# A change to a kernel

A Trainium2 kernel in raw Bass. Each change is traced through the code before it is run; then its result is given, and at the end why.

## The inputs

From the reference program:

~~~python
D_MODEL = 1024
BATCH = 1
SEQ = 256
DEPTH = 2
HEAD_DIM = 64
N_HEADS = D_MODEL // HEAD_DIM
N_KV_GROUPS = 2
HEADS_PER_GROUP = N_HEADS // N_KV_GROUPS
KV_DIM = N_KV_GROUPS * HEAD_DIM
CMP_BLOCK = 32
CMP_STRIDE = 16
CMP_HIDDEN = 256
SEL_BLOCK = 64
N_SELECT = 16
WINDOW = 512
Q_BLOCK = 128
SEL_FORCE = 100.0
ROPE_THETA = 10000.0
SCALE = HEAD_DIM ** -0.5
LRU_WIDTH = D_MODEL
LRU_HEADS = 16
LRU_BLOCK = LRU_WIDTH // LRU_HEADS
LRU_C = 8.0
CONV_WIDTH = 4
SSM_INNER = D_MODEL
SSM_HEAD_DIM = 64
SSM_HEADS = SSM_INNER // SSM_HEAD_DIM
SSM_GROUPS = 2
SSM_STATE = 128
SSM_CHUNK = 128
SSM_CONV_DIM = SSM_INNER + 2 * SSM_GROUPS * SSM_STATE
PEER_HEADS = 8
PEER_KEYS = 128
PEER_EXPERTS = PEER_KEYS * PEER_KEYS
PEER_QUERY_DIM = 256
PEER_HALF = PEER_QUERY_DIM // 2
PEER_TOPK = 16
PEER_CHUNK = 128
N_BRANCH = 3
IN_COLS = sum(IN_SIZES)
EPS = 1e-6
NEG = -1e30
kernel_name = 'hybrid_nsa_rglru_ssd_peer'
~~~

The reference program's inputs, by name, type and shape:

~~~text
x: float32 [1, 256, 1024]
positions: int32 [1, 256]
mix_norm_g: float32 [2, 1024]
w_in: float32 [2, 1024, 9536]
q_norm_g: float32 [2, 64]
k_norm_g: float32 [2, 64]
cmp_pe_k: float32 [2, 32, 64]
cmp_pe_v: float32 [2, 32, 64]
cmp_k_w1: float32 [2, 2048, 256]
cmp_k_w2: float32 [2, 256, 64]
cmp_v_w1: float32 [2, 2048, 256]
cmp_v_w2: float32 [2, 256, 64]
lru_conv_w: float32 [2, 4, 1024]
lru_conv_b: float32 [2, 1024]
lru_w_r: float32 [2, 16, 64, 64]
lru_b_r: float32 [2, 1024]
lru_w_i: float32 [2, 16, 64, 64]
lru_b_i: float32 [2, 1024]
lru_lambda: float32 [2, 1024]
ssm_conv_w: float32 [2, 4, 1536]
ssm_conv_b: float32 [2, 1536]
ssm_dt_bias: float32 [2, 16]
ssm_a_log: float32 [2, 16]
ssm_d: float32 [2, 16]
ssm_norm_g: float32 [2, 1024]
w_branch: float32 [2, 3, 1024, 1024]
w_out: float32 [2, 1024, 1024]
ffn_norm_g: float32 [2, 1024]
peer_w_q: float32 [2, 1024, 2048]
peer_sub_keys: float32 [2, 8, 2, 128, 128]
peer_u: float32 [2, 16384, 1024]
peer_v: float32 [2, 16384, 1024]
~~~

## The kernel

This version passes the check below. Parts that the changes do not touch are left out, as marked.

~~~python
from contextlib import ExitStack
import numpy as np
import concourse.bass as bass
from concourse import mybir
ALU = mybir.AluOpType
ACT = mybir.ActivationFunctionType
F32 = mybir.dt.float32
I32 = mybir.dt.int32
U32 = mybir.dt.uint32
F32R = mybir.dt.float32r
AX = mybir.AxisListType.X
P = 128
D = 1024
S = 256
L = 2
NT = S // P
KT = D // P
DH = 64
G = 2
NP = 8
NCMP = 15
CROWS = 31
EPS = 1e-6
SCALE = DH ** -0.5
NEG = -1e30
HALF = DH // 2
FX = 12
CONV = 4
PAD = CONV - 1
SH = 16
PH = 8
TOPK = 16
NKEY = 128
KV0, KV1, Q0, LX0, W1K, W1V, XBC0, LG0, MG0, Z0 = 0, 1, 2, 4, 6, 7, 8, 11, 13, 19
BR0, OUT0, PQ0 = 21, 27, 29
GROUPS = 33
PIECES = 2 * GROUPS
WCOL = 2048
RING = 4
HIS = 3
FIRST = 2
UNSPLIT = range(2 * W1K, 2 * XBC0)
HALF_LRU = 4
SHARED = range(2 * BR0, 2 * BR0 + 11)
KV_COLS = 832
VC, VS, VW, GATE, DTC = 384, 512, 640, 768, 816
_vec = {}
_at = 0
for _name, _n in (("conv_w", 32), ("conv_b", 8), ("b_r", 8), ("b_i", 8), ("lam", 8),
                  ("xconv_w", 48), ("xconv_b", 12), ("ssm_g", 8), ("pe", 32)):
    _vec[_name] = (_at, _at + _n)
    _at += _n
VEC = _at
LRU_W = 2 * KT * P
W2 = 2 * 2 * DH
SMALL = VEC + LRU_W + W2
ROW_DTB, ROW_ALOG, ROW_D, ROW_QG, ROW_KG, ROWS = 0, 16, 32, 48, 112, 176
C_ID, C_UP, C_STRICT, C_CAUSAL, C_CMPB, C_CMPM, C_INV, C_IOTA, CONSTS = (
    0, 128, 256, 384, 640, 672, 704, 736, 864)
TWO_PI = 2 * np.pi
PI_A = 6.28125
PI_B = float(np.float32(np.float32(round((TWO_PI - PI_A) * 2 ** 21)) / 2 ** 21))
PI_C = float(TWO_PI - PI_A - PI_B)
ROUND = 1.5 * 2 ** 23
SIN_MAX = 3.1415925
STEPS = PH * TOPK
# ... lines 67 to 73 stand in the diff
    "adt_upper": 8, "attended": 16, "attended_split": 1, "attended_taken": 4, "branch_hi": 2, "branch_taken": 12,
    "candidates": 5, "cb": 1, "cb_masked": 1, "cb_times_decay": 8, "choiceT_taken": 2, "choice_turned": 2,
    "cmp_blocks": 4, "cmp_exp": 2, "cmp_gelu": 1, "cmp_hiddenT_taken": 1, "cmp_hidden_turned": 1, "cmp_kT_taken": 1,
    "cmp_k_normed": 1, "cmp_k_root": 1, "cmp_k_squares": 1, "cmp_k_turned": 1, "cmp_masked": 4, "cmp_out": 1,
    "cmp_probs": 2, "cmp_scores": 2, "coefficients": 16, "decay": 8, "exp_a": 1, "expert_gated": 31, "expert_gelu": 64,
    "expert_softmax_exp": 2, "expert_unit_multiplied": 256, "expert_weight_hi": 256, "expert_weight_lo_dve": 128,
    "expert_weight_lo_pool": 128, "expert_weights_loaded_0": 1024, "expert_weights_loaded_1": 1024,
    "expert_weights_loaded_2": 1024, "expert_weights_loaded_3": 1024, "experts_chosen": 1, "ffn_row_loaded": 16,
    "first_weights_loaded_0": 16, "first_weights_loaded_1": 16, "gatedT_taken": 4, "gated_normed": 4, "gated_root": 4,
    "gated_split": 1, "gated_turned": 4, "gated_y": 4, "gates_sigmoid": 1, "gates_spread": 64, "gates_taken_act": 64,
    "gates_taken_dve": 64, "hT_high": 4, "hT_taken": 4, "h_normed": 4, "h_root": 2, "h_turned": 4, "k_root": 2,
    "k_squares": 2, "k_turned_by_position": 2, "key_scores": 8, "key_scores_taken": 8, "kvT_taken": 2, "kv_turned": 2,
    "lru_conv": 2, "lru_exp": 2, "lru_gate_multiplied": 8, "lru_gated": 1, "lru_gelu": 1, "lru_half_done": 2,
    "lru_log_a": 2, "lru_one_minus_a2": 2, "lru_root": 2, "lru_split": 1, "merge_sigmoid": 3, "merged_split": 1,
    "norm_gain_loaded": 16, "norm_root": 2, "one_hots": 64, "one_hots_weighted_act": 64, "one_hots_weighted_pool": 64,
    "out_first_tokens": 3, "pads_zero": 2, "probsT_taken_act": 32, "probsT_taken_dve": 8, "probs_hi": 64,
    "probs_lo": 64, "probs_scaled": 16, "probs_turned": 16, "qT_taken": 4, "q_root": 2, "q_squares": 2, "q_turned": 4,
    "q_turned_by_position": 2, "row_exp": 16, "row_max": 16, "rows_loaded": 16, "scores": 16, "scores_taken": 32,
    "segsum": 8, "small_loaded": 16, "softplus_exp": 1, "softplus_in": 1, "ssd_sums": 1, "ssd_y": 8, "ssd_y_taken": 4,
    "ssm_conv": 1, "ssm_silu": 1, "state": 2, "state_taken": 2, "subkeys_loaded": 16, "unit_multiplied": 66,
    "unit_taken": 60, "values_first_tokens": 1, "weight_hi": 62, "weight_lo_dve": 56, "weight_lo_pool": 6,
    "weights_loaded_0": 256, "weights_loaded_1": 256, "weights_loaded_2": 256, "weights_loaded_3": 256, "xT_high": 4,
    "xT_taken": 4, "x_ffn": 4, "x_mixed": 4, "x_normed": 4, "x_times_dt": 2, "x_turned": 4, "xs_turned": 5, "y_off": 2,
    "z_silu": 1,
}
def constants():
    c = np.zeros((P, CONSTS), np.float32)
    k, j = np.arange(P)[:, None], np.arange(P)[None, :]
    c[:, C_ID:C_ID + P] = k == j
    c[:, C_UP:C_UP + P] = k <= j
    c[:, C_STRICT:C_STRICT + P] = k > j
    c[:, C_CAUSAL + P:C_CAUSAL + 2 * P] = np.where(j > k, NEG, 0)
    for t in range(NT):
        end = 16 * np.arange(NCMP)[None, :] + 31
        ok = end <= k + t * P
        c[:, C_CMPB + 16 * t:C_CMPB + 16 * t + NCMP] = np.where(ok, 0, NEG)
        c[:, C_CMPM + 16 * t:C_CMPM + 16 * t + NCMP] = ok
    c[:, C_INV:C_INV + HALF] = np.float32(10000.0) ** (-np.arange(HALF, dtype=np.float32) / HALF)
    c[:, C_IOTA:C_IOTA + NKEY] = np.arange(NKEY)
    return c
class Chain:
    def __init__(self, eng, sem):
        self.eng, self.sem, self.n = eng, sem, 0
    def add(self, ins):
        ins.then_inc(self.sem, 1)
        self.n += 1
    def settle(self):
        self.eng.wait_ge(self.sem, self.n)
    def link(self, ins):
        self.add(ins)
        self.settle()
def over(ap, n):
    return ap.unsqueeze(2).to_broadcast([ap.shape[0], ap.shape[1], n])
def times(ap, n):
    return ap.unsqueeze(1).to_broadcast([ap.shape[0], n, ap.shape[1]])
def trunk(nc, x_in, pos_tok, pos_row, const, wstream, small, rows, mix_row, ffn_row, subkeys, xstream, out):
    V, A, PE, PO = nc.vector, nc.scalar, nc.tensor, nc.gpsimd
    with ExitStack() as ctx:
        def sb(name, shape, dt=F32, where=ctx):
            return where.enter_context(nc.sbuf_tensor(name, shape, dt))
        def sem(name):
            return ctx.enter_context(nc.semaphore(name))
        bank = [ctx.enter_context(nc.psum_tensor(f"bank{i}", [P, 512], F32)) for i in range(8)]
        cst = sb("cst", [P, CONSTS])
        ident = cst[:, C_ID:C_ID + P]
        upper = cst[:, C_UP:C_UP + P]
        strict = cst[:, C_STRICT:C_STRICT + P]
        x = sb("x", [P, NT, D])
        featH, featL = sb("featH", [P, KT, S], F32R), sb("featL", [P, KT, S], F32R)
        rope_c = sb("rope_c", [P, NT, DH])
        rope_s = sb("rope_s", [P, NT, DH])
        reset_log = sb("reset_log", [P, S])
        eps = sb("eps", [P, 1])
        st = sb("st", [P, 64])
        layer_at = nc.sbuf_base
        s_in = sem("inputs_loaded")
        s_setup, s_cst, s_xin = sem("setup"), sem("constants_loaded"), [sem(f"x_loaded_{t}") for t in range(NT)]
        s_gain, s_fh, s_fhh = sem("norm_gain_loaded"), sem("xT_high"), sem("hT_high")
        s_first = [sem(f"first_weights_loaded_{u}") for u in range(FIRST)]
        s_outh, s_vsum = sem("out_first_tokens"), sem("values_first_tokens")
# ... lines 154 to 199 left out
        s_chosen, s_gt, s_gttk = sem("experts_chosen"), sem("choice_turned"), sem("choiceT_taken")
        s_xl = [sem(f"expert_weights_loaded_{i}") for i in range(XR)]
        s_xhi, s_xlo_pool, s_xlo_dve = sem("expert_weight_hi"), sem("expert_weight_lo_pool"), sem("expert_weight_lo_dve")
        s_xu, s_uev, s_gated = sem("expert_unit_multiplied"), sem("expert_gelu"), sem("expert_gated")
        s_hot, s_wp, s_wa = sem("one_hots"), sem("one_hots_weighted_pool"), sem("one_hots_weighted_act")
        s_gates = sem("gates_spread")
        s_gev_v, s_gev_a = sem("gates_taken_dve"), sem("gates_taken_act")
# ... lines 207 to 210 left out
        def layer_programs(layer):
# ... lines 212 to 215 left out
            def past(s):
                return layer * PER_LAYER[s.name]
# ... lines 218 to 242 left out
            def split_hi(act, u):
# ... lines 244 to 249 left out
                A.activation(hi, w, ACT.Copy).then_inc(s_hi, 1)
# ... lines 251 to 292 left out
            with mix:
# ... lines 294 to 340 left out
                with mid:
# ... lines 342 to 689 left out
                    def mixer_scalar(act):
# ... lines 691 to 693 left out
                        for t in range(NT):
# ... lines 695 to 699 left out
                            A.activation(st[:, 2 + t:3 + t], st[:, t:t + 1], ACT.Sqrt, bias=eps[:], scale=1 / D).then_inc(s_ssq, 1)
                            if layer == 0:
                                split_hi(act, t)
                            for h in range(2):
                                act.wait_ge(s_nt, past(s_nt) + 2 * t + h + 1)
                                A.activation(featH[:, 4 * h:4 * h + 4, t * P:(t + 1) * P],
                                             bank[4 + 2 * t + h][:].rearrange("p (f s) -> p f s", f=4), ACT.Copy).then_inc(s_fh, 1)
# ... lines 707 to 710 left out
                        def take(u, dst, cols=256):
                            act.wait_ge(s_proj, past(s_proj) + u + 1)
                            A.activation(dst, bank_of(place(u))[:, 0:2 * cols].rearrange("p (f s) -> p f s", f=2),
                                         ACT.Copy).then_inc(s_evac, 1)
# ... lines 715 to 732 left out
                        for n in range(4):
                            take(2 * Q0 + n, tok_q[:, :, 256 * n:256 * (n + 1)])
                            next_hi(2 * Q0 + n)
                            if n == 0:
                                for t in range(NT):
                                    act.wait_ge(s_kr, past(s_kr) + t + 1)
                                    A.activation(st[:, 8 + 6 * t:14 + 6 * t], st[:, 8 + 6 * t:14 + 6 * t], ACT.Sqrt,
                                                 scale=1 / DH).then_inc(s_krt, 1)
# ... lines 741 to 746 left out
                        for n in range(3):
                            take(LX + n, lxT[:, 2 * n:2 * n + 2, PAD:])
                            if n == 0:
                                next_hi(LX + n)
                                for t in range(NT):
                                    act.wait_ge(s_qr, past(s_qr) + t + 1)
                                    A.activation(st[:, 20 + 16 * t:36 + 16 * t], st[:, 20 + 16 * t:36 + 16 * t], ACT.Sqrt,
                                                 scale=1 / DH).then_inc(s_qrt, 1)
                        for t in range(NT):
                            act.wait_ge(s_kvt, past(s_kvt) + t + 1)
                            for j, c in enumerate((0, 3)):
                                for g in range(G):
                                    src = bank[4 + t][g * DH:(g + 1) * DH, c * P:(c + 1) * P]
                                    A.activation(cT[0:DH, j, g, t * P:(t + 1) * P], src, ACT.Copy)
                                    if t == 0:
                                        A.activation(cT[DH:P, j, g, 0:P - 1], src[:, 1:P], ACT.Copy)
                                    else:
                                        A.activation(cT[DH:P, j, g, P - 1:S - 1], src, ACT.Copy)
                            A.activation(kT[:, :, t * P:(t + 1) * P],
                                         bank[4 + t][:, P:3 * P].rearrange("p (b s) -> p b s", b=2),
                                         ACT.Copy).then_inc(s_kvtev, 1)
# ... lines 768 to 775 left out
                        A.activation(chT[:], bank[7][:, 0:4 * CROWS].rearrange("p (j c) -> p j c", j=4), ACT.Copy).then_inc(s_chtev, 1)
                        filler(XBC + 1)
                        act.wait_ge(s_cksq, past(s_cksq) + 1)
                        A.activation(kst[:, 0:2], kst[:, 0:2], ACT.Sqrt, scale=1 / DH).then_inc(s_ckrt, 1)
                        filler(XBC + 2)
                        act.wait_ge(s_ckt, past(s_ckt) + 1)
                        A.activation(kcmpT[:], bank[7][:, 0:NCMP], ACT.Copy).then_inc(s_cktev, 1)
# ... lines 783 to 791 left out
                        def take_turned(n):
# ... lines 793 to 795 left out
                            A.activation(pTk[0][:, n % 2, :], bank[4][:], ACT.Copy).then_inc(s_ptev_a, 1)
                            A.activation(pcT[:, n % 2, :], bank[7][0:NCMP, 0:2 * P], ACT.Copy).then_inc(s_ptev_a, 1)
# ... lines 798 to 810 left out
                        def lru_exp(half):
                            act.wait_ge(s_la, past(s_la) + half + 1)
                            A.activation(lru_a[:], gate_r[:], ACT.Exp, scale=-1.0)
                            A.activation(a_sq[:], gate_r[:], ACT.Exp, scale=-2.0)
# ... lines 815 to 818 left out
                        def take_xs(n):
                            c, h = n // 2, n % 2
                            act.wait_ge(s_xt, past(s_xt) + n + 1)
                            A.activation(xs_tok[:, c, h * 512:(h + 1) * 512], bank_of(XS + n)[:], ACT.Copy).then_inc(s_evac, 1)
# ... lines 823 to 827 left out
                        for n in range(1, len(units) + 1):
# ... lines 829 to 842 left out
                            else:
# ... lines 844 to 846 left out
                                A.activation(b_tok[:], bank_of(BTOK)[:, 0:2 * P].rearrange("p (g n) -> p g n", g=G), ACT.Copy
# ... lines 848 to 874 left out
                        A.activation(yaH[:], yaT, ACT.Copy).then_inc(s_y0, 1)
                        take_z(0)
                        for g in range(G):
                            act.wait_ge(s_s0, past(s_s0) + g + 1)
                            A.activation(s0[:, g, :], bank[4 + g][:], ACT.Copy).then_inc(s_s0ev, 1)
# ... lines 880 to 887 left out
                        A.activation(lgH[:], lgT[:], ACT.Copy).then_inc(s_y0, 1)
# ... lines 889 to 898 left out
                        for n in range(4):
# ... lines 900 to 903 left out
                            A.activation(st[:, 12 + n:13 + n], st[:, 8 + n:9 + n], ACT.Sqrt, bias=eps[:],
                                         scale=2 / D).then_inc(s_zrt, 1)
# ... lines 906 to 1367 left out
            late_at = layer_at + EXPERT_SMALL + 4 * EARLY * S
            key_at = layer_at + EXPERT_SMALL + 4 * NKEY * S - 4 * NT * 16 * P
            s_key = alias("s_key", [P, NT, 16, P], F32, offset=key_at)
            xr_hi = alias("xr_hi", [P, XR, D], F32R, offset=layer_at)
            xr = alias("xr", [P, XR, D], F32, offset=layer_at + 4 * XR * D)
            xr_lo = alias("xr_lo", [P, XR, D], F32R, offset=layer_at + 4 * XR * D)
            assert (PIECES - 4) % RING == 2 and 2 * XR * D == RING * WCOL
            def x_load(sp, m):
                if m >= XR:
                    sp.wait_ge(s_xu, past(s_xu) + m - XR + 1)
                else:
                    sp.wait_ge(s_proj, past(s_proj) + PIECES - 4 + m // 2 + 1)
                sp.dma_start(xr[:, m % XR], xstream[layer * (2 * NKEY) + m]).then_inc(s_xl[m % XR], 16)
            def x_hi(act, m):
                if m >= 2 * NKEY:
                    return
                act.wait_ge(s_xl[m % XR], past(s_xl[m % XR]) + 16 * (m // XR + 1))
                if m >= XR:
                    act.wait_ge(s_xu, past(s_xu) + m - XR + 1)
                A.activation(xr_hi[:, m % XR], xr[:, m % XR], ACT.Copy).then_inc(s_xhi, 1)
            def x_lo(eng, m):
                eng.wait_ge(s_xhi, past(s_xhi) + m + 1)
                (PO if m < NKEY else V).tensor_tensor(
                    xr_lo[:, m % XR], xr[:, m % XR], xr_hi[:, m % XR].bitcast(F32), ALU.subtract
                ).then_inc(s_xlo_pool if m < NKEY else s_xlo_dve, 1)
            ffn = ExitStack()
            with ffn:
# ... lines 1395 to 1398 left out
                with ExitStack() as tmp:
# ... lines 1400 to 1402 left out
                    def ffn_sync(sp):
# ... lines 1404 to 1410 left out
                        for m in range(XR):
                            x_load(sp, m)
                    def ffn_scalar(act):
                        split_hi(act, OU + 3)
                        A.activation(st[:, 62:63], eps[:], ACT.Sqrt)
                        for t in range(NT):
                            act.wait_ge(s_xout, past(s_xout) + 2 * t + 2)
                            ach.link(A.activation(sq[:], x[:, t, :], ACT.Square, accum_out=st[:, t:t + 1]))
                            A.activation(st[:, 2 + t:3 + t], st[:, t:t + 1], ACT.Sqrt, bias=eps[:], scale=1 / D).then_inc(s_hrt, 1)
                            if t == 0:
                                split_hi(act, QU)
                            for h in range(2):
                                act.wait_ge(s_ht, past(s_ht) + 2 * t + h + 1)
                                A.activation(featH[:, 4 * h:4 * h + 4, t * P:(t + 1) * P],
                                             bank[4 + 2 * t + h][:].rearrange("p (f s) -> p f s", f=4), ACT.Copy).then_inc(s_fhh, 1)
                            split_hi(act, QU + 1 + t)
                        for n in range(8):
                            act.wait_ge(s_proj, past(s_proj) + QU + n + 1)
                            A.activation(qpT[:, 2 * n:2 * n + 2, :],
                                         bank[(QU + n) % 4][:].rearrange("p (f s) -> p f s", f=2), ACT.Copy).then_inc(s_evac, 1)
                            split_hi(act, QU + n + HIS)
                        for n in range(8):
                            act.wait_ge(s_ps, past(s_ps) + n + 1)
                            A.activation(s_key[:, n // 4, 4 * (n % 4):4 * (n % 4) + 4, :],
                                         bank[4 + n % 2][:].rearrange("p (f s) -> p f s", f=4), ACT.Copy).then_inc(s_psev, 1)
                        act.wait_ge(s_proj, past(s_proj) + PIECES)
                        for m in range(XR - 1):
                            x_hi(act, m)
                    def ffn_gpsimd(pool):
                        for m in range(XR - 1):
                            x_lo(pool, m)
# ... lines 1442 to 1510 left out
                                               subk[:, hx, :], start=True, stop=True)
                            mm.then_inc(s_ps, 1)
            wide.close()
            with ExitStack() as tmp:
                sb("expert_pieces", [P, 2 * XR * D], F32, tmp)
                pair_at = nc.sbuf_base
                sb("third_hot", [P, 2, 2, S], F32, tmp)
                p_hi = alias("p_hi", [P, 2, 2, S], F32R, offset=pair_at)
                hot = sb("hot", [P, 2, 2, GB, P], F32, tmp)
                choice = sb("choice", [P, 3, S], F32, tmp)
                acts_at = nc.sbuf_base
                assert acts_at + 4 * EARLY * S == late_at
                acts = sb("acts", [P, NKEY, S], F32, tmp)
                QUARTER = NKEY // 4
                acts_lo = [alias(f"acts_lo_{q}", [P, QUARTER, S], F32R, offset=acts_at + 4 * q * QUARTER * S)
                           for q in range(4)]
                free_at = [late_at]
                def early_sb(name, shape, dt=F32):
                    t = alias(name, [P] + shape, dt, offset=free_at[0])
                    free_at[0] += 4 * int(np.prod(shape))
                    assert free_at[0] <= key_at
                    return t
                cand = early_sb("cand", [PH, 256])
                top_v, top_iu, top_i = early_sb("top_v", [16, TOPK]), early_sb("top_iu", [16, TOPK], U32), early_sb("top_i", [16, TOPK])
                cut = early_sb("cut", [256])
                best, pos = early_sb("best", [PH, TOPK]), early_sb("pos", [PH, TOPK], U32)
                part, partf = early_sb("part", [STEPS], U32), early_sb("partf", [STEPS])
                sel = early_sb("sel", [NT, 3, STEPS])
                gs = early_sb("gs", [NT, 2, PH])
                GT = S // GB
                GBANKS = 3
                IOTA_BANK = 3
                UBANKS = 4
                LAG = 3
                VU = NKEY
                LATE_PAIRS = (NKEY - EARLY) // 2
                AFTER = 4
                MIXED = NKEY - EARLY - AFTER
                LATE_FROM = LATE_PAIRS - AFTER // 2
                hot3 = alias("hot3", [P, 2, GB, P], F32, offset=pair_at)
                def hots(g):
                    return (hot[:, 0], hot[:, 1], hot3[:])[g % 3]
                def gelu_step(q):
                    return 2 * q + 5
                def spread_before(q):
                    return gelu_step(q) - LAG + 1 if q < LATE_FROM else GT
                def multiplied(g):
                    return sum(spread_before(q) <= g for q in range(LATE_PAIRS))
                def spread(g, c):
                    return (acts[:, c, GB * g:GB * (g + 1)],
                            bank[g % GBANKS][:].rearrange("p (s i) -> p i s", s=GB)[:, c, :])
                def pslot(r):
                    return r % 2
                def ubank(m):
                    return bank[IOTA_BANK + 1 + (m // 2) % UBANKS]
                def gate_rows(t):
                    return sel[:, t, 2, :].rearrange("p (h k) -> p h k", h=PH)
                def expert_sync(sp):
                    for m in range(XR, 2 * NKEY):
                        x_load(sp, m)
                        if layer + 1 < L:
                            if m == VU + 72:
                                programs[layer + 1]["gains"](sp)
                                programs[layer + 1]["vectors"](sp)
                            elif m in (VU + 92, VU + 98):
                                programs[layer + 1]["load_first"](sp, (m - VU - 92) // 6)
                def expert_tensor(pe):
                    def u_unit(m):
                        b = ubank(m)[:, (m % 2) * S:(m % 2 + 1) * S]
                        r = m // 2 - UBANKS
                        if r >= 0 and m % 2 == 0:
                            pe.wait_ge(s_uev, past(s_uev) + r + 1)
                            if r >= EARLY // 2:
                                pe.wait_ge(s_gated, past(s_gated) + r - EARLY // 2 + 1)
                        pe.wait_ge(s_xlo_pool, past(s_xlo_pool) + m + 1)
                        w = [a[:, m % XR].rearrange("p (k c) -> p k c", k=KT) for a in (xr_hi, xr_lo)]
                        for k in range(KT):
                            mm = three_passes(b, [a[:, k, :] for a in w], [a[:, k, :] for a in feat],
                                              k == 0, k == KT - 1)
                        mm.then_inc(s_xu, 1)
# ... lines 1591 to 1597 stand in the diff
                                    tr = PE.transpose(bank[t][:, j * P:(j + 1) * P], sel[:, t, j, :], ident)
                                tr.then_inc(s_gt, 1)
                    for g in range(GT):
                        if g >= GBANKS:
                            pe.wait_ge(s_gev_a, past(s_gev_a) + g - GBANKS + 1)
                            pe.wait_ge(s_gev_v, past(s_gev_v) + g - GBANKS + 1)
                        else:
                            pe.wait_ge(s_gttk, past(s_gttk) + NT)
                        pe.wait_ge(s_wp, past(s_wp) + g + 1)
                        pe.wait_ge(s_wa, past(s_wa) + g + 1)
                        for j in range(GB):
                            mm = PE.matmul(bank[g % GBANKS][:, j * P:(j + 1) * P], hots(g)[:, 0, j, :], hots(g)[:, 1, j, :],
                                           start=True, stop=True)
                        mm.then_inc(s_gates, 1)
                        if g < MIXED:
                            u_unit(EARLY + g)
                    for m in range(EARLY + MIXED, NKEY):
                        u_unit(m)
                    pe.wait_ge(s_gev_v, past(s_gev_v) + GT)
                    pe.wait_ge(s_gev_a, past(s_gev_a) + GT)
                    def value(i, t):
                        pe.wait_ge(s_plo, past(s_plo) + i // 2 + 1)
                        pe.wait_ge(s_xlo_dve, past(s_xlo_dve) + i + 1)
                        m = VU + i
                        ph = p_hi[:, pslot(i // 2), i % 2, t * P:(t + 1) * P]
                        pl = acts_lo[i // QUARTER][:, i % QUARTER, t * P:(t + 1) * P]
                        for p, w, first_one, last in ((ph, xr_hi, True, False), (ph, xr_lo, False, False), (pl, xr_hi, False, True)):
                            for h in range(2):
                                mm = PE.matmul(bank[2 * t + h][:], p, w[:, m % XR, h * 512:(h + 1) * 512],
                                               start=first_one and i == 0, stop=last and i == NKEY - 1)
                        return mm
                    for i in range(NKEY - TAIL):
                        value(i, 0)
                        value(i, 1).then_inc(s_xu, 1)
                    for i in range(NKEY - TAIL, NKEY):
                        mm = value(i, 0)
                    mm.then_inc(s_vsum, 1)
                    for i in range(NKEY - TAIL, NKEY):
                        value(i, 1).then_inc(s_xu, 1)
                def expert_scalar(act):
                    def pair(m):
                        return ubank(m)[:].rearrange("p (i s) -> p i s", i=2)
                    def activations(m):
                        act.wait_ge(s_xu, past(s_xu) + m + 1)
                        A.activation(acts[:, m - 1:m + 1, :], pair(m), ACT.Gelu_apprx_tanh).then_inc(s_uev, 1)
                    def late_activations(q):
                        m = EARLY + 2 * q + 1
                        n = GB * spread_before(q)
                        act.wait_ge(s_xu, past(s_xu) + m + 1)
                        last = A.activation(pair(m)[:, :, 0:n], pair(m)[:, :, 0:n], ACT.Gelu_apprx_tanh)
# ... lines 1648 to 1671 stand in the diff
                            A.activation(a, b, ACT.Copy).then_inc(s_gev_a, 1)
                        for q in range(LATE_FROM):
                            if gelu_step(q) == g:
                                late_activations(q)
                    def p_hi_pair(r):
                        if r < NKEY // 2:
                            if r >= 2:
                                act.wait_ge(s_xu, past(s_xu) + VU + 2 * (r - 2) + 2)
# ... lines 1680 to 1694 stand in the diff
                            programs[layer + 1]["split_hi"](act, (i - 100) // 6)
                    if layer + 1 < L:
                        A.activation(st[:, 62:63], eps[:], ACT.Sqrt)
# ... lines 1698 to 1711 stand in the diff
                        c = cut[:, 0:P]
                        dch.link(V.max(top_v[:, hx, 0:8], s))
                        dch.add(V.max_index(top_iu[:, hx, 0:8], top_v[:, hx, 0:8], s))
                        dch.link(V.match_replace(c, top_v[:, hx, 0:8], s, -3e38))
                        dch.link(V.max(top_v[:, hx, 8:16], c))
                        dch.add(V.max_index(top_iu[:, hx, 8:16], top_v[:, hx, 8:16], c))
                    def candidates():
                        dch.settle()
                        dch.add(V.tensor_copy(top_i[:], top_iu[:]))
                        tv = top_v[:].rearrange("p (h x) k -> p h x k", x=2)
                        dch.add(V.tensor_tensor(cand[:].rearrange("p h (a b) -> p h a b", a=TOPK),
                                                tv[:, :, 0, :].unsqueeze(3).to_broadcast([P, PH, TOPK, TOPK]),
                                                tv[:, :, 1, :].unsqueeze(2).to_broadcast([P, PH, TOPK, TOPK]), ALU.add))
                        dch.settle()
                    def pair_top(h):
                        s = cand[:, h, :]
                        dch.link(V.max(best[:, h, 0:8], s))
                        dch.add(V.max_index(pos[:, h, 0:8], best[:, h, 0:8], s))
                        dch.link(V.match_replace(cut[:], best[:, h, 0:8], s, -3e38))
                        dch.link(V.max(best[:, h, 8:16], cut[:]))
                        dch.add(V.max_index(pos[:, h, 8:16], best[:, h, 8:16], cut[:]))
                    def chosen(t):
                        dch.settle()
                        V.tensor_tensor(gate_rows(t), best[:], over(best[:, :, 0], TOPK), ALU.subtract).then_inc(s_cand, 1)
                        pf = pos[:].rearrange("p h k -> p (h k)")
                        ti = top_i[:].rearrange("p (h x) k -> p h x k", x=2)
                        for half in range(2):
                            dch.link(V.tensor_scalar(part[:], pf, (4, 15)[half], None,
                                                     (ALU.logical_shift_right, ALU.bitwise_and)[half]))
                            dch.link(V.tensor_copy(partf[:], part[:]))
                            for c in range(PH // 2):
                                place = bank[c % GBANKS][:].rearrange("p (r m) -> p r m", m=16)
                                rows = slice(2 * c * TOPK, 2 * (c + 1) * TOPK)
                                dch.link(V.tensor_tensor(place, over(partf[:, rows], 16), times(iota[:, 0:16], 2 * TOPK),
                                                         ALU.is_equal))
                                heads = place.rearrange("p (h k) m -> p h k m", h=2)
                                dch.link(V.tensor_tensor(heads, heads, ti[:, 2 * c:2 * c + 2, half, :].unsqueeze(2).to_broadcast(
                                    [P, 2, TOPK, 16]), ALU.mult))
                                dch.add(V.tensor_reduce(sel[:, t, half, rows], place, AX, ALU.add))
                    iota = bank[IOTA_BANK][:, 0:NKEY]
                    dve.wait_ge(s_psev, past(s_psev) + 4)
                    dch.add(V.tensor_copy(iota, cst[:, C_IOTA:C_IOTA + NKEY]))
                    for t in range(NT):
                        dve.wait_ge(s_psev, past(s_psev) + 4 * (t + 1))
                        for hx in range(16):
                            key_top(t, hx)
                        candidates()
                        for h in range(PH):
                            pair_top(h)
                        chosen(t)
                    dve.sem_inc(s_cand, 1)
                    for t in range(NT):
                        dve.wait_ge(s_gexp, past(s_gexp) + t + 1)
                        dch.link(V.tensor_reduce(gs[:, t, 0, :], gate_rows(t), AX, ALU.add))
                        dch.link(V.reciprocal(gs[:, t, 1, :], gs[:, t, 0, :]))
                        dch.link(V.tensor_tensor(gate_rows(t), gate_rows(t), over(gs[:, t, 1, :], TOPK), ALU.mult))
                    dve.sem_inc(s_chosen, 1)
                    for t in range(NT):
                        dve.wait_ge(s_gt, past(s_gt) + t + 1)
                        V.tensor_copy(choice[:, :, t * P:(t + 1) * P],
                                      bank[t][:, 0:3 * P].rearrange("p (j s) -> p j s", j=3)).then_inc(s_gttk, 1)
                    dve.wait_ge(s_gttk, past(s_gttk) + NT)
                    def gated(q):
                        n = GB * spread_before(q)
                        m = EARLY + 2 * q
                        dve.wait_ge(s_uev, past(s_uev) + EARLY // 2 + q + 1)
                        dve.wait_ge(s_gev_a, past(s_gev_a) + spread_before(q))
                        a = acts[:, m:m + 2, 0:n]
                        V.tensor_tensor(a, a, ubank(m)[:].rearrange("p (i s) -> p i s", i=2)[:, :, 0:n], ALU.mult
                                        ).then_inc(s_gated, 1)
                    for g in range(GT + LAG):
                        if g < GT:
                            if g >= 3:
                                dve.wait_ge(s_gates, past(s_gates) + g - 2)
                            V.tensor_tensor(hots(g), iota.unsqueeze(1).unsqueeze(1).to_broadcast([P, 2, GB, NKEY]),
                                            choice[:, 0:2, GB * g:GB * (g + 1)].unsqueeze(3).to_broadcast([P, 2, GB, NKEY]),
                                            ALU.is_equal).then_inc(s_hot, 1)
                        if g >= LAG:
                            dve.wait_ge(s_gates, past(s_gates) + g - LAG + 1)
                            dve.wait_ge(s_uev, past(s_uev) + EARLY // 2 + multiplied(g - LAG))
                            a, b = spread(g - LAG, slice(0, EARLY + 2 * multiplied(g - LAG)))
                            V.tensor_tensor(a, a, b, ALU.mult).then_inc(s_gev_v, 1)
                        for q in range(LATE_FROM):
                            if gelu_step(q) + 1 == g:
                                gated(q)
                    dve.wait_ge(s_gev_a, past(s_gev_a) + GT)
                    dve.wait_ge(s_gev_v, past(s_gev_v) + GT)
                    def p_lo_pair(r):
                        if r < NKEY // 2:
                            dve.wait_ge(s_phi, past(s_phi) + r + 1)
# ... lines 1802 to 1815 stand in the diff
                        if layer + 1 < L and i in (103, 109):
                            programs[layer + 1]["split_lo"](dve, (i - 103) // 6)
                def add_sums(dve, t):
                    if t == 0:
                        dve.wait_ge(s_vsum, past(s_vsum) + 1)
                    else:
                        dve.wait_ge(s_xu, past(s_xu) + 2 * NKEY)
                    for h in range(2):
                        xv = x[:, t, h * 512:(h + 1) * 512]
                        V.tensor_tensor(xv, xv, bank[2 * t + h][:], ALU.add).then_inc(s_xffn, 1)
            programs.append({
                "sync": (mixer_sync, ffn_sync, expert_sync), "tensor": (mixer_tensor, ffn_tensor, expert_tensor),
                "scalar": (mixer_scalar, ffn_scalar, expert_scalar), "gpsimd": (mixer_gpsimd, ffn_gpsimd, expert_gpsimd),
                "vector": (mixer_vector, ffn_vector, expert_vector), "gains": gains, "vectors": vectors,
                "load_first": load_first, "split_hi": split_hi, "split_lo": split_lo, "add_sums": add_sums,
            })
        for layer in range(L):
            layer_programs(layer)
        with nc.Block(no_gpsimd_drain=True) as block:
            @block.sync
            def _(sp):
                for p in programs:
                    for stage in p["sync"]:
                        stage(sp)
                for t in range(NT):
                    sp.wait_ge(s_xffn, L * PER_LAYER["x_ffn"] - 2 * NT + 2 * (t + 1))
                    sp.dma_start(out[t * P:(t + 1) * P, :], x[:, t, :]).then_inc(s_store, 16)
                sp.wait_ge(s_store, 16 * NT)
            @block.tensor
            def _(pe):
                for p in programs:
                    for stage in p["tensor"]:
                        stage(pe)
            @block.scalar
            def _(act):
                for p in programs:
                    for stage in p["scalar"]:
                        stage(act)
            @block.gpsimd
            def _(pool):
                for p in programs:
                    for stage in p["gpsimd"]:
                        stage(pool)
            @block.vector
            def _(dve):
                for p in programs:
                    for stage in p["vector"]:
                        stage(dve)
                for t in range(NT):
                    programs[L - 1]["add_sums"](dve, t)
def _tiles(w):
    k, n = w.shape
    return w.reshape(k // P, P, n).transpose(1, 0, 2).reshape(P, -1)
def _vectors(v):
    return v.reshape(-1, P).T
def _layout(a):
    heads = [g * NP + i for i in range(NP) for g in range(G)]
    q_cols = np.concatenate([np.arange(h * DH, (h + 1) * DH) for h in heads])
    gate_cols = np.concatenate([np.arange(3 * h, 3 * h + 3) for h in heads])
    kv = 1024 + np.arange(768).reshape(6, 128)
    ag = 1792 + gate_cols
    lx, lg, z = 1840, 2864, 3888
    xbc, dt, mg = 4912, 6448, 6464
    stream = np.zeros((L, PIECES, P, WCOL), np.float32)
    small = np.zeros((L, P, SMALL), np.float32)
    rows = np.zeros((L, ROWS), np.float32)
    for l in range(L):
        w = a["w_in"][l]
        def put(g, cols):
            for h in range(2):
                c = cols[:, 256 * h:256 * (h + 1)]
                stream[l, 2 * g + h].reshape(P, KT, 256)[:, :, 0:c.shape[1]] = _tiles(c).reshape(P, KT, -1)
        put(KV0, w[:, np.concatenate([kv[0], kv[2], kv[4], kv[1]])])
        put(KV1, w[:, np.concatenate([kv[3], kv[5], ag, dt + np.arange(SH)])])
        for g in range(2):
            put(Q0 + g, w[:, q_cols[512 * g:512 * (g + 1)]])
            put(LX0 + g, w[:, lx + 512 * g:lx + 512 * (g + 1)])
            put(LG0 + g, w[:, lg + 512 * g:lg + 512 * (g + 1)])
            put(Z0 + g, w[:, z + 512 * g:z + 512 * (g + 1)])
            put(OUT0 + g, a["w_out"][l][:, 512 * g:512 * (g + 1)])
# ... lines 1896 to 1926 left out
    xs = np.empty((L, 2 * NKEY, P, D), np.float32)
    xs[:, :NKEY] = a["peer_u"].reshape(L, NKEY, NKEY, KT, P).transpose(0, 2, 4, 3, 1).reshape(L, NKEY, P, D)
    xs[:, NKEY:] = a["peer_v"].reshape(L, NKEY, NKEY, D).transpose(0, 2, 1, 3)
    return {
        "x": a["x"].reshape(S, D), "pos_tok": a["positions"].reshape(NT, P).T, "pos_row": a["positions"].reshape(S),
        "const": constants(), "wstream": stream.reshape(L * PIECES, P, WCOL), "small": small, "rows": rows,
        "mix_row": a["mix_norm_g"], "ffn_row": a["ffn_norm_g"], "subkeys": sk, "xstream": xs.reshape(L * 2 * NKEY, P, D),
# ... lines 1934 to 1947 left out
~~~

## The check

Each version is built for the chip and then run in the instruction-level simulator with its race detector on. The run must end, and the outputs must be finite and agree with the reference within bounds. A version can fail by a data race, a semaphore race, a deadlock, NaN or inf, wrong values, a read of memory that it has not written, or a refusal by the build. The simulator fills memory that was never written with NaN and refuses most reads of bytes that still belong to an earlier tile.

## Change 1, to the kernel above

~~~diff
--- before.py
+++ after.py
@@ -67,7 +67,7 @@
 RESET_LOG = 1e4
 XR = 4
 TAIL = 3
-EARLY = 66
+EARLY = 62
 GB = 4
 EXPERT_SMALL = 4 * (2 * XR * D + 2 * 512 + 2 * 2 * GB * P + 3 * S)
 PER_LAYER = {
@@ -1591,7 +1591,7 @@
                     pe.wait_ge(s_psev, past(s_psev) + 8)
                     for m in range(EARLY):
                         u_unit(m)
-                        if m == EARLY - 5:
+                        if m == EARLY - 7:
                             pe.wait_ge(s_chosen, past(s_chosen) + 1)
                             for t in range(NT):
                                 for j in range(3):
@@ -1648,24 +1648,28 @@
                         if n < S:
                             last = A.activation(acts[:, m - 1:m + 1, n:S], pair(m)[:, :, n:S], ACT.Gelu_apprx_tanh)
                         last.then_inc(s_uev, 1)
+                    def weighted(g):
+                        act.wait_ge(s_hot, past(s_hot) + g + 1)
+                        h1, s = hots(g)[:, 0, GB - 1, :], GB * g + GB - 1
+                        A.activation(h1, h1, ACT.Copy, scale=choice[:, 2, s:s + 1]).then_inc(s_wa, 1)
                     for m in range(EARLY):
-                        if m + XR - 1 < EARLY:
+                        if m == EARLY - 2:
+                            act.wait_ge(s_gttk, past(s_gttk) + NT)
+                            for h in range(3):
+                                weighted(h)
+                        if m + XR - 1 < EARLY + 2:
                             x_hi(act, m + XR - 1)
                         if m % 2:
                             activations(m)
-                        if m == EARLY - 7:
+                        if m == EARLY - 13:
                             act.wait_ge(s_cand, past(s_cand) + 2 + NT + 1)
                             for t in range(NT):
                                 A.activation(gate_rows(t), gate_rows(t), ACT.Exp).then_inc(s_gexp, 1)
                     for g in range(GT + LAG):
-                        if EARLY + g < NKEY:
+                        if g >= 2 and EARLY + g < NKEY:
                             x_hi(act, EARLY + g)
-                        if g == 0:
-                            act.wait_ge(s_gttk, past(s_gttk) + NT)
-                        if g < GT:
-                            act.wait_ge(s_hot, past(s_hot) + g + 1)
-                            h1, s = hots(g)[:, 0, GB - 1, :], GB * g + GB - 1
-                            A.activation(h1, h1, ACT.Copy, scale=choice[:, 2, s:s + 1]).then_inc(s_wa, 1)
+                        if 3 <= g < GT:
+                            weighted(g)
                         if g >= LAG:
                             act.wait_ge(s_gev_v, past(s_gev_v) + g - LAG + 1)
                             a, b = spread(g - LAG, slice(EARLY + 2 * multiplied(g - LAG), NKEY))
@@ -1680,15 +1684,16 @@
                             if r == EARLY // 2:
                                 act.wait_ge(s_gated, past(s_gated) + LATE_PAIRS)
                             A.activation(p_hi[:, pslot(r)], acts[:, 2 * r:2 * r + 2, :], ACT.Copy).then_inc(s_phi, 1)
+                    act.wait_ge(s_gev_v, past(s_gev_v) + GT)
+                    act.wait_ge(s_gev_a, past(s_gev_a) + GT)
+                    for r in range(2):
+                        p_hi_pair(r)
                     x_hi(act, VU)
                     for q in range(LATE_FROM, LATE_PAIRS):
                         late_activations(q)
                         x_hi(act, VU + q - LATE_FROM + 1)
-                    act.wait_ge(s_gev_v, past(s_gev_v) + GT)
-                    act.wait_ge(s_gev_a, past(s_gev_a) + GT)
-                    p_hi_pair(0)
                     for i in range(NKEY):
-                        if i % 2 == 0:
+                        if i and i % 2 == 0:
                             p_hi_pair(i // 2 + 1)
                         x_hi(act, VU + i + XR - 1)
                         if layer + 1 < L and i in (100, 106):
@@ -1698,14 +1703,13 @@
                 def expert_gpsimd(pool):
                     for m in range(XR - 1, EARLY):
                         x_lo(pool, m)
+                    pool.wait_ge(s_gttk, past(s_gttk) + NT)
                     for g in range(GT):
-                        if EARLY + g < NKEY:
-                            x_lo(pool, EARLY + g)
-                        if g == 0:
-                            pool.wait_ge(s_gttk, past(s_gttk) + NT)
                         pool.wait_ge(s_hot, past(s_hot) + g + 1)
                         h1, n = hots(g)[:, 0, 0:GB - 1, :], GB - 1
                         PO.tensor_tensor(h1, h1, over(choice[:, 2, GB * g:GB * g + n], P), ALU.mult).then_inc(s_wp, 1)
+                        if EARLY + g < NKEY:
+                            x_lo(pool, EARLY + g)
                 def expert_vector(dve):
                     def key_top(t, hx):
                         s = s_key[:, t, hx, :]
@@ -1802,14 +1806,15 @@
                             i = 2 * r % QUARTER
                             V.tensor_tensor(acts_lo[2 * r // QUARTER][:, i:i + 2, :], acts[:, 2 * r:2 * r + 2, :],
                                             p_hi[:, pslot(r)].bitcast(F32), ALU.subtract).then_inc(s_plo, 1)
+                    for r in range(2):
+                        p_lo_pair(r)
                     x_lo(dve, VU)
                     for q in range(LATE_FROM, LATE_PAIRS):
                         gated(q)
                         x_lo(dve, VU + q - LATE_FROM + 1)
-                    p_lo_pair(0)
                     dve.wait_ge(s_gated, past(s_gated) + LATE_PAIRS)
                     for i in range(NKEY):
-                        if i % 2 == 0:
+                        if i and i % 2 == 0:
                             p_lo_pair(i // 2 + 1)
                         if i + XR - 1 < NKEY:
                             x_lo(dve, VU + i + XR - 1)
~~~

### Trace

**Step 1. The hunks in order.**
- `EARLY = 66` becomes 62. This moves `late_at`, `LATE_PAIRS`, `MIXED`, `LATE_FROM` and every unit index built on them.
- PE: the `s_chosen` wait and the transposes into `bank[0]`, `bank[1]` move to `m == EARLY - 7`.
- ACT: `weighted(g)` is factored out. Groups 0 to 2 run at `m == EARLY - 2`, after `s_gttk`. The early `x_hi` bound grows to `EARLY + 2`, the Exp moves to `EARLY - 13`, and the later loop does `x_hi` from g = 2 and `weighted` from g = 3.
- ACT tail: the waits on `s_gev_v`/`s_gev_a` and `p_hi_pair(0)`, `p_hi_pair(1)` come before `x_hi(VU)`.
- Pool: `s_gttk` is waited before the loop, and `x_lo(EARLY + g)` now follows the one-hot multiply.
- DVE tail: `p_lo_pair(0)`, `p_lo_pair(1)` come before `x_lo(VU)`.

**Step 2. The derived numbers.** GT = 256/4 = 64. LATE_PAIRS = (128 − 62)/2 = 33 (was 31), MIXED = 128 − 62 − 4 = 62 (was 58), LATE_FROM = 33 − 2 = 31 (was 29). The last in-loop gelu is q = 30 at `gelu_step` = 65, and its `gated` comes at g = 66. The ACT and DVE loops run g = 0..66, so both are reached. `spread_before(30)` = 63, so n = 252 < 256. These fit.

**Step 3. Memory moved by EARLY.** `acts_at + 4 * EARLY * S == late_at` still holds, as both sides use EARLY. `late_at` falls by 4 · 4 · 256 = 4096 bytes while `key_at` is fixed, so the small buffers gain room. Could `activations(m)` overwrite `sel`? It writes columns 0 to 61 only, and `sel` begins beyond column 62. Late columns are first written by the ACT copy at g = 3, after `s_gttk`, which follows the transposes that read `sel`. No overlap.

**Step 4. The moved Exp and transposes.** ACT runs Exp at m = 49, after `activations(49)`, which needs `s_xu` 50. PE runs units 0 to 55, then waits `s_chosen`. Unit 55 needs `x_hi(55)`, issued at ACT m = 52, which does not depend on the transposes. DVE gets `s_gexp`, posts `s_chosen`, PE transposes, and DVE posts `s_gttk`. ACT needs the result first at m = 57, where `x_hi(60)` waits for `s_xu` 57. There is no cycle.

**Step 5. The early weighting.** At m = 60 ACT waits `s_gttk`, then `s_hot` 1, 2, 3. DVE writes hots 0 to 2 without a `s_gates` wait, so these arrive. ACT scales row GB − 1 and Pool rows 0 to 2, which are disjoint. Then `x_hi(63)` waits `s_xu` 60, and PE can finish unit 59. `x_hi(62)` came at m = 59. The later ACT loop starts with `x_hi(64)` at g = 2. Its last is g = 65, `x_hi(127)`. All high halves 0 to 127 are produced in order, provided the units feeding them complete.

**Step 6. The Pool loop, first trips.** After `x_lo(61)` and `s_gttk`, g = 0 multiplies rows and does `x_lo(62)`, whose `s_xhi` 63 was posted at ACT m = 59. At g = 1 comes `x_lo(63)`; at g = 2, `x_lo(64)`, with `x_hi(64)` needing `s_xu` 61. PE at g = 0 needs `s_wp` 1 and `s_wa` 1, both available, then unit 62. The start is free of a cycle.

**Step 7. A middle trip.** At PE g = 12, unit 74 needs `s_xlo_pool` 75, from Pool g = 12. ACT `x_hi(74)` at g = 12 waits `s_xu` 71, which is unit 70 from PE g = 8. The bank reuse needs gelu q = 2, done at ACT g = 9. This holds.

**Step 8. The Pool loop, last trips.** The loop is `for g in range(GT)`, so g ends at 63. `if EARLY + g < NKEY` allows up to 127, but 62 + 63 = 125. With EARLY = 66 the guard stopped at g = 61 with unit 127, so the loop covered everything. Now the last is `x_lo(125)`. Are units 126 and 127 done elsewhere? `ffn_gpsimd` does 0 to 2, the first loop 3 to 61, this loop 62 to 125: 126 increments of `s_xlo_pool` in layer 0. The whole of `expert_gpsimd` is visible, ending at `def expert_vector`. DVE calls of `x_lo` begin at VU = 128 and increment `s_xlo_dve`. Units 126 and 127 have no low half.

**Step 9. Who waits for them.** PE, after its g loop, runs `for m in range(EARLY + MIXED, NKEY)`, which is 124 to 127. `u_unit(126)` does `pe.wait_ge(s_xlo_pool, past(s_xlo_pool) + m + 1)`, which is 127 in layer 0. The semaphore holds 126. Could Pool's layer 1 work supply the rest? Its next `x_lo(0)` first waits `s_xhi` at 256 + 1. ACT is still in layer 0: `late_activations(32)` waits `s_xu` 128, and PE has posted only 126. ACT therefore cannot reach layer 1's `x_hi`, and no increment can come. DVE stops at `gated(32)`, which waits `s_uev` 64.

**Step 10. The remaining places.** `p_hi_pair(0)` and `p_hi_pair(1)` overwrite bytes shared with `hot3`. The wait on `s_gev_v` 64 follows all gate matmuls, so that reuse is ordered. `p_lo_pair(0)` waits `s_phi` 1, already posted before `x_hi(VU)`. `"expert_gated": 31` is unchanged while `gated` now runs 33 times, so layer 1's `s_gated` waits pass two counts early. For the PE bank reuse, its `s_gev_v` wait still covers the read: at g = 12 it needs DVE's multiply 9, issued after `gated(2)`. ScalarE and VectorE queues are strict FIFO per the Trainium skill's PSUM page. Layer 1's `s_gated` waits are not reached in any case.

**Step 11. Weighing.** The missing two Pool trips are certain on every schedule and strike in layer 0, before the stale count in layer 1 can matter. The forecast is a hang, with PE waiting at `u_unit(126)` for a 127th `s_xlo_pool` increment that no engine can issue.

Verdict before the run: it deadlocks (chance of passing: 2 in 100).

### Result

The version deadlocked.

~~~text
DeadlockException: Deadlock detected!
simulate(): machine quiescent with 53 timeline(s) still parked — deadlock:
  core 0 I-22445: parked on SemWait { wait: SyncWait { sync_type: semaphore, id: 236, ant_name: Some("expert_unit_multiplied"), wait_mode: sem_ge_imm, wait_value: Some(128), wait_reg: None }, receive_overhead_ns: 8 }
  core 0 I-25324: parked on SemWait { wait: SyncWait { sync_type: semaphore, id: 182, ant_name: Some("coefficients"), wait_mode: sem_ge_imm, wait_value: Some(17), wait_reg: None }, receive_overhead_ns: 35 }
[cut]
~~~

## Trying a fix

Steps 8 and 9 found it. ACT's `late_activations(32)` is parked on `expert_unit_multiplied` 128, because PE's unit 126 lacks Pool's low half. `coefficients` 17 is likely Pool's in layer 1; the rest is cut. Pool needs two more trips; step 10's `"expert_gated"` must be 33.

~~~diff
--- before.py
+++ after.py
@@ -76,5 +76,5 @@
     "cmp_blocks": 4, "cmp_exp": 2, "cmp_gelu": 1, "cmp_hiddenT_taken": 1, "cmp_hidden_turned": 1, "cmp_kT_taken": 1,
     "cmp_k_normed": 1, "cmp_k_root": 1, "cmp_k_squares": 1, "cmp_k_turned": 1, "cmp_masked": 4, "cmp_out": 1,
-    "cmp_probs": 2, "cmp_scores": 2, "coefficients": 16, "decay": 8, "exp_a": 1, "expert_gated": 31, "expert_gelu": 64,
+    "cmp_probs": 2, "cmp_scores": 2, "coefficients": 16, "decay": 8, "exp_a": 1, "expert_gated": 33, "expert_gelu": 64,
     "expert_softmax_exp": 2, "expert_unit_multiplied": 256, "expert_weight_hi": 256, "expert_weight_lo_dve": 128,
     "expert_weight_lo_pool": 128, "expert_weights_loaded_0": 1024, "expert_weights_loaded_1": 1024,
@@ -1711,4 +1711,6 @@
                         if EARLY + g < NKEY:
                             x_lo(pool, EARLY + g)
+                    for m in range(EARLY + GT, NKEY):
+                        x_lo(pool, m)
                 def expert_vector(dve):
                     def key_top(t, hx):
~~~

Pool now also makes low halves 126 and 127, whose high halves ACT posts at g = 64 and 65, so `s_xlo_pool` reaches 128 and PE finishes. `gated` runs 31 + 2 = 33 times per layer, matching the table. The value stage and layer 1 have not yet run with this change, so a hidden race or wrong count there is the remaining risk; the pair order of the tails traces cleanly. Passing is likely. Chance of passing: 88 in 100.

The patched version passed the check.

The run confirms that the two added low halves end the deadlock and that both layers complete and agree with the reference; it was not run on a chip. The patch cures the fault and gives up no part of the change. The `"expert_gated": 33` entry matches the recount, but no run tested that hunk alone. That `coefficients` belongs to Pool is a guess at left-out lines.

## Why change 1 failed

The rule comes from the code: every waited count needs an increment that can still be issued. With `EARLY = 66` the range up to `NKEY` held 62 units, so GT = 64 trips were enough and the guard `EARLY + g < NKEY` was what ended them; now 66 are needed. By the code, a chip would hang too: no other reachable instruction increments that semaphore.

The trace in hindsight. Steps 8 and 9 decided it, and they hold. Recounted: 3 + 59 + 64 = 126 low halves from Pool.

Step 10's stale count is mended in the patched version, so the pass does not show whether 31 would have failed. Step 10 argued only the PE wait; the ACT and DVE waits on `s_gated` in layer 1 were left unexamined. The pass settles nothing about a chip.

To carry over. When a constant that sets where a range starts is lowered, check each loop with a fixed trip count that was meant to reach the range's end: the guard inside may no longer be what stops it. Recount each semaphore's increments against the largest value waited for, and against any per-layer table built on them.
